# A change to a kernel

A Trainium2 kernel in Tile for eight cores. Each change is traced through the code before it is run; then its result is given, and at the end why.

## The inputs

From the reference program:

~~~python
D_MODEL = 2048
BATCH = 1
SEQ = 256
DEPTH = 1
N_MEM = 256
EPS = 1e-5
D_MIX = D_MODEL
D_A = D_MIX // 2
D_B = D_MIX - D_A
CHUNK = 128
A_GROUPS = 8
A_GROUP_DIM = D_A // A_GROUPS
HEAD_DIM = 64
B_Q_HEADS = D_B // HEAD_DIM
B_KV_HEADS = 2
B_GROUP = B_Q_HEADS // B_KV_HEADS
WINDOW = 128
BLOCK = 128
X_HEADS = 4
X_HEAD_DIM = D_MODEL // X_HEADS
D_FF = 5632
IN_COLS = 2 * D_A + D_B + 2 * B_KV_HEADS * HEAD_DIM
NEG = -1e30
kernel_name = "hybrid_sgu_swa_sink_macaron_layer"
_drawn_inputs = setup_float32
def setup_float32(seed: int = 0) -> dict:
    key = jax.random.key(0)
    ks = jax.random.split(key, 32)
    L, D, F = DEPTH, D_MODEL, D_FF
    def nrm(k, shape, scale):
        return jax.random.normal(k, shape, dtype=jnp.float32) * scale
    def gain(k, shape):
        return 1.0 + 0.05 * jax.random.normal(k, shape, dtype=jnp.float32)
    return {
        "x": nrm(ks[0], (BATCH, SEQ, D), 1.0),
        "mem": nrm(ks[1], (BATCH, N_MEM, D), 1.0),
        "g_ffn1": gain(ks[2], (L, D)),
        "w1_gate": nrm(ks[3], (L, D, F), D ** -0.5),
        "w1_up": nrm(ks[4], (L, D, F), D ** -0.5),
        "w1_down": nrm(ks[5], (L, F, D), F ** -0.5),
        "g_mix": gain(ks[6], (L, D)),
        "w_in": nrm(ks[7], (L, D, IN_COLS), D ** -0.5),
        "g_v": gain(ks[8], (L, D_A)),
        "w_s": nrm(ks[9], (L, A_GROUPS, CHUNK, CHUNK), 0.5 * CHUNK ** -0.5),
        "b_s": 1.0 + 0.1 * jax.random.normal(ks[10], (L, A_GROUPS, CHUNK), dtype=jnp.float32),
        "sinks": nrm(ks[11], (L, B_Q_HEADS), 0.5),
        "g_a_out": gain(ks[12], (L, D_A)),
        "g_b_out": gain(ks[13], (L, D_B)),
        "w_out": nrm(ks[14], (L, D_MIX, D), D_MIX ** -0.5),
        "g_x": gain(ks[15], (L, D)),
        "g_mem": gain(ks[16], (L, D)),
        "w_xq": nrm(ks[17], (L, D, D), D ** -0.5),
        "w_xkv": nrm(ks[18], (L, D, 2 * D), D ** -0.5),
        "w_xo": nrm(ks[19], (L, D, D), D ** -0.5),
        "g_ffn2": gain(ks[20], (L, D)),
        "w2_gate": nrm(ks[21], (L, D, F), D ** -0.5),
        "w2_up": nrm(ks[22], (L, D, F), D ** -0.5),
        "w2_down": nrm(ks[23], (L, F, D), F ** -0.5),
        "g_final": gain(ks[24], (D,)),
    }
def setup_float32(seed=0):
    import zlib
    import numpy as np
    out = dict(_drawn_inputs(seed))
    spreads = {}
    factors = {'g_v': 7.448, 'sinks': 4.316, 'g_x': 8.0, 'g_mem': 8.0, 'g_ffn2': 3.952}
    for name, (base, spread) in spreads.items():
        noise = np.random.default_rng([zlib.crc32(name.encode()), seed]).standard_normal(out[name].shape)
        drawn = base * np.exp(spread * noise) if base else spread * noise
        out[name] = __import__('jax').numpy.asarray(drawn.astype(out[name].dtype))
    for name, factor in factors.items():
        out[name] = (out[name] * factor).astype(out[name].dtype)
    return out
def setup_inputs():
    return {k: jnp.asarray(v).astype(jnp.bfloat16) for k, v in setup_float32(0).items()}
~~~

## The kernel

This version passes the check below. Parts that the changes do not touch are left out, as marked.

~~~python
import ml_dtypes
import numpy as np
import concourse.tile as tile
import concourse.bass as bass
from concourse import mybir
from concourse.masks import make_identity
BF = mybir.dt.bfloat16
FP = mybir.dt.float16
F32 = mybir.dt.float32
C8 = ("core_a", "core_b", "hbm")
C4 = ("core_a", "core_b")
AF = mybir.ActivationFunctionType
# ... lines 13 to 34 left out
class K:
    def __init__(self, tc, ins, outs):
        self.tc, self.nc, self.ins, self.out = tc, tc.nc, ins, outs[0]
    def ps(self, shape, dt=F32, name="bank"):
        return self.pp.tile(shape, dt, tag="b", name=name)
    def wload(self, out, in_):
        d = self.nc.sync.dma_start(out=out, in_=in_)
        q = self.wq
        if len(q) >= self.depth:
            self.tc.add_manual_dep(
                d.ins, q[-self.depth].ins.name,
                mybir.DependencyInfo(mybir.DependencyClass.Sync, mybir.DependencyReason.DATA),
                reason="queue depth")
        q.append(d)
        if self.gate is not None:
            self.tc.add_manual_dep(
                d.ins, self.gate.ins.name,
                mybir.DependencyInfo(mybir.DependencyClass.Sync, mybir.DependencyReason.DATA),
                reason="paced load")
            self.gate = None
        return d
# ... lines 56 to 64 left out
    def diag(self, col, n, name):
        d = self.tmp.tile([128, n, 128], F32, tag="diag", name=name)
        for i in range(n):
            self.nc.vector.tensor_scalar(out=d[:, i], in0=self.identF, scalar1=col[:, i:i + 1], scalar2=None, op0=ALU.mult)
        return d
    def bcast(self, d, n, out):
        p = self.ps([128, n * 128])
        self.nc.tensor.matmul(p[:], self.onesF[:], d[:].rearrange("p a b -> p (a b)"), start=True, stop=True)
        self.nc.vector.tensor_copy(out, p[:])
    def send(self, out, in_, pat="R p f -> S p R f", rearrange=False):
        cc = self.cc
        s = cc.sems[self.nsem]
        self.nsem += 1
        kw = {"rearrange": pat} if rearrange else {"repeat": pat}
        inc = cc.remote_dma_broadcast_einops(out, in_, remote_sem=s, **kw)
        return (s, inc, out)
    def recv(self, tok):
        s, inc, out = tok
        self.cc.wait_inc(s, inc, acquire=[out])
    FT = (320, 448, 576, 0, 128, 256)
    def load_gu(self, w, gate, up):
        g = gate[0].rearrange("(k p) f -> p k f", p=128)
        u = up[0].rearrange("(k p) f -> p k f", p=128)
        ks = self.gu_groups
        for a, b in ks:
            self.wload(w[:, a:b, 1024:1408], g[:, a:b, 320:704])
            self.wload(w[:, a:b, 576:1024], u[:, a:b, 256:704])
        for a, b in ks:
            self.wload(w[:, a:b, 256:576], g[:, a:b, 0:320])
            self.wload(w[:, a:b, 0:256], u[:, a:b, 0:256])
    def gu_cols(self, j, x):
        f = self.FT[j]
# ... lines 97 to 107 stand in the diff
        nc.vector.tensor_tensor(out=t[0:rows], in0=gate, in1=rsb[0:rows], op=ALU.mult)
        s = tmp.tile([128, 256], F32, tag="gs", name="gs")
        nc.scalar.activation(s[0:rows], t[0:rows], AF.Silu)
        u = tmp.tile([128, 256], F32, tag="gup", name="gup")
        upr = rsb[128 - rows:128]
        nc.vector.tensor_tensor(out=u[0:rows], in0=up, in1=upr, op=ALU.mult)
        nc.vector.tensor_tensor(out=dst, in0=s[0:rows], in1=u[0:rows], op=ALU.mult)
    def gate_up(self, w, rhs, korder, rsb_fn, split, mid=None, done=None, order=(0, 1), late=None):
        nc = self.nc
        rsb = None
        for pos, c in enumerate(order):
            njs = (3, 2)[c]
            banks = [self.ps([128, 2, 256], name="gu") for _ in range(njs)]
            tail = self.ps([128, 256], name="gut") if c == 1 else None
            def mm(j, ki):
                k = korder[ki]
# ... lines 124 to 130 stand in the diff
            for ki in range(split):
                for j in range(njs):
                    mm(j, ki)
                if tail is not None:
                    mmt(ki)
                if pos == 0 and ki == 3 and mid is not None:
                    mid()
            if rsb is None:
                rsb = rsb_fn()
            elif late is not None:
                late()
            for j in range(njs):
                for ki in range(split, 16):
                    mm(j, ki)
                a = self.acts.tile([128, 256], FP, tag="act%d" % (3 * c + j), name="act")
                self.act_piece(banks[j][:, 0], banks[j][:, 1], 128, rsb, a[:])
                done(3 * c + j, a)
            if tail is not None:
                for ki in range(split, 16):
                    mmt(ki)
                a = self.acts.tile([64, 256], FP, tag="act5", name="act")
                self.act_piece(tail[0:64], tail[64:128], 64, rsb, a[:])
                done(5, a)
    def down_steps(self, wd, wdt, order):
        for j in order:
            for r in range(8):
                if j < 5:
                    yield j, self.actall[j][:, r], wd[:, r, j]
                else:
                    yield 5, self.actall[5][0:64, r], wdt[:, r]
    def fill(self, ns):
        while ns > 0 and self.fillers:
            try:
                ns -= next(self.fillers[0])
            except StopIteration:
                self.fillers.pop(0)
    def build(self):
        tc, nc, ins = self.tc, self.nc, self.ins
# ... lines 169 to 175 stand in the diff
        mm, V, S, P = nc.tensor.matmul, nc.vector, nc.scalar, nc.gpsimd
        W1 = big.tile([128, 16, 1408], BF, tag="gu", name="W1")
        WD1 = big.tile([128, 5, 2048], BF, tag="wd", name="WD1")
        WD1t = big.tile([64, 2048], BF, tag="wdt", name="WD1t")
        xT = big.tile([128, 16, 256], FP, tag="t8a", name="xT")
        xn = big.tile([128, 2, 2048], BF, tag="t8b", name="xn")
        win_t = big.tile([128, 16, 576], BF, tag="win", name="win_t")
        self.actall = [rb.tile([128, 8, 256], FP, name="actall%d" % j) for j in range(6)]
        H0 = [rb.tile([128, 8, 256], FP, name="H0%d" % i) for i in range(2)]
        H1 = [rb.tile([128, 8, 256], FP, name="H1%d" % i) for i in range(2)]
        ssma = rb.tile([128, 8, 2], F32, name="ssma")
        ss1a = [rb.tile([128, 8, 1], F32, name="ss1a%d" % i) for i in range(2)]
        ssva = [rb.tile([128, 8, 1], F32, name="ssva%d" % i) for i in range(2)]
        ssya = [rb.tile([128, 8, 2], F32, name="ssya%d" % i) for i in range(2)]
# ... lines 190 to 193 left out
        F, Pall = H0, H0[1][:, :, 0:256]
        Kall, Vall, parts, Mall = self.actall[2:4], self.actall[0:2], self.actall[0:2], self.actall[4:6]
        gsA = sm.tile([16, 128], BF, name="gsA")
        gsB = sm.tile([11, 128], BF, name="gsB")
        x = ins["x"][0]
        nc.gpsimd.dma_start(out=gsA[:], in_=ins["g_ffn1"].rearrange("a (k p) -> (a k) p", p=128))
        for c in range(2):
            nc.sync.dma_start(out=xn[:, 0, c * 1024:(c + 1) * 1024], in_=x[0:128, c * 1024:(c + 1) * 1024])
            nc.scalar.dma_start(out=xn[:, 1, c * 1024:(c + 1) * 1024], in_=x[128:256, c * 1024:(c + 1) * 1024])
        identF = sm.tile([128, 128], F32, name="identF")
        make_identity(nc, identF[:])
        identF = identF[:]
        self.identF = identF
        identB = sm.tile([128, 128], BF, name="identB")
# ... lines 208 to 213 stand in the diff
        P.memset(onesB[:], 1.0)
        self.nhalf = sm.tile([128, 4], F32, name="nhalf")
        P.memset(self.nhalf[:], -0.5)
        self.junk = sm.tile([128, 1], F32, name="junk")
        self.load_gu(W1, ins["w1_gate"], ins["w1_up"])
        mo = sm.tile([128, 2, 256], BF, name="mo")
        self.wload(mo[:], ins["mem"][0].rearrange("(h p) f -> p h f", p=128)[:, :, bass.ds(pid * 256, 256)])
        xo = sm.tile([128, 2, 256], BF, name="xo")
        self.wload(xo[:], x.rearrange("(h p) f -> p h f", p=128)[:, :, bass.ds(pid * 256, 256)])
        for r, n, nm in ((0, 2, "g_mem"), (2, 2, "g_mix"), (4, 2, "g_x"), (6, 2, "g_ffn2"), (8, 1, "g_v"), (9, 1, "g_a_out"), (10, 1, "g_b_out")):
            nc.gpsimd.dma_start(out=gsB[r:r + n], in_=ins[nm].rearrange("a (k p) -> (a k) p", p=128))
        wsn = sm.tile([128, 128], BF, name="wsn")
        nc.gpsimd.dma_start(out=wsn[:], in_=ins["w_s"][0, 0])
        bsb = sm.tile([128, 128], BF, name="bsb")
        nc.gpsimd.dma_start(out=bsb[:], in_=ins["b_s"][0].to_broadcast([128, 128]))
        gfb = sm.tile([128, 256], BF, name="gfb")
# ... lines 230 to 242 stand in the diff
        V.tensor_copy(gT[:, 0:16], gp[:])
        gmem, gmix, gx, gf2 = gT[:, 16:18], gT[:, 18:20], gT[:, 20:22], gT[:, 22:24]
        gv, ga, gb = gT[:, 24:25], gT[:, 25:26], gT[:, 26:27]
        def transposes(k0, on_act):
            p = self.ps([128, 4, 256], BF, name="tp")
            for kk in range(4):
                for h in range(2):
                    nc.tensor.transpose(p[:, kk, h * 128:(h + 1) * 128], xn[:, h, (k0 + kk) * 128:(k0 + kk + 1) * 128], identB[:])
            if not on_act:
                V.tensor_tensor(out=xT[:, k0:k0 + 4], in0=p[:], in1=gT[:, k0:k0 + 4].unsqueeze(2).to_broadcast([128, 4, 256]), op=ALU.mult)
            else:
                for kk in range(4):
                    S.activation(xT[:, k0 + kk], p[:, kk], AF.Copy, scale=gT[:, k0 + kk:k0 + kk + 1])
# ... lines 256 to 262 stand in the diff
        st = {}
        def mid1():
            for h in range(2):
                j1 = sm.tile([128, 2048], BF, tag="hgx", name="j1")
                S.activation(j1[:], xn[:, h], AF.Square, accum_out=ssx[:, h:h + 1])
            st["d"] = self.diag(self.rs_col(ssx[:], 2, 1.0 / 2048, "rsx"), 2, "dx")
        mp = sm.tile([128, 2, 256], FP, tag="qT", name="mp")
        def rsb1():
            self.bcast(st["d"], 2, rs1b[:])
            return rs1b
        def prep():
# ... lines 274 to 279 stand in the diff
                    nc.tensor.transpose(mop[:, j, h * 128:(h + 1) * 128], mo[:, h, j * 128:(j + 1) * 128], identB[:])
            for j in range(2):
                V.tensor_scalar(out=mp[:, j], in0=mop[:, j], scalar1=gmem[:, j:j + 1], scalar2=None, op0=ALU.mult)
            ssm = sm.tile([128, 2], F32, name="ssm")
            for h in range(2):
# ... lines 285 to 295 stand in the diff
            for g in range(2):
                V.tensor_copy(maskS[:, g, 0:256], tab[:, 0:256])
                V.tensor_scalar(out=maskS[:, g, 256:257], in0=sinkb[:, g:g + 1], scalar1=8.0, scalar2=None, op0=ALU.mult)
        with tc.collective(replica_groups=G, shared_outs=[t[:] for t in shared], sems=44) as cc:
            self.cc = cc
            acts = {}
            self.gate_up(W1, lambda k: xT[:, k], list(range(16)), rsb1, 8, mid1, acts.__setitem__, (0, 1), prep)
            self.depth = 3
            kvraw = big.tile([128, 16, 256], BF, tag="t8b", name="kvraw")
            for a in range(0, 16, 8):
                self.wload(kvraw[:, a:a + 8], win[:, a:a + 8, 3072:3328])
            for dst, i in ((128, 1), (0, 0), (320, 2)):
                for a in range(0, 16, 8):
# ... lines 309 to 351 stand in the diff
            down(0)
            V.tensor_copy(win_t[:, :, 256:320], kvraw[:, :, bass.ds((pidv // 4) * 64 + 128, 64)])
# ... lines 354 to 364 stand in the diff
            gu_ = [sm.tile([128, 128], FP, name="gu%d" % h) for h in range(2)]
            gvn = [sm.tile([128, 128], F32, name="gvn%d" % h) for h in range(2)]
            yg = [sm.tile([128, 2, 128], FP, tag="hg", bufs=4, name="yg") for _ in range(2)]
            D = [dict(), dict()]
            def win_v(h):
# ... lines 370 to 376 stand in the diff
                c = (0, 320, 448)[i]
                for k in range(16):
                    mm(D[h]["z"][:, i], win_t[:, k, c:c + 128], H0[h][:, k // 2, (k % 2) * 128:(k % 2 + 1) * 128], start=k == 0, stop=k == 15)
            def rs1(h):
                self.recv(ts1[h])
                r = D[h]["r1"] = self.rs_sum(ss1a[h], 1, 2048, "r1%d" % h)
                D[h]["d1"] = self.diag(r, 1, "d1")
            def rs1bc(h):
                r1b = D[h]["r1b"] = sm.tile([128, 128], F32, name="r1b%d" % h)
                self.bcast(D[h]["d1"], 1, r1b[:])
            def evac_v(h):
                zv, r1 = D[h]["zv"], D[h]["r1"]
                V.tensor_scalar(out=vs[h][:], in0=zv[:, 128:192], scalar1=r1[:, 0:1], scalar2=None, op0=ALU.mult)
# ... lines 390 to 401 left out
                D[h]["sp"] = [self.ps([128, 257], name="sp") for _ in range(2)]
# ... lines 403 to 409 left out
            def softmax(h):
                n = 128 * (h + 1)
                sp = D[h]["sp"]
# ... lines 413 to 420 left out
            def expn(h):
                n = 128 * (h + 1)
                sp = D[h]["sp"]
                mx, den, pr, pn = D[h]["sm"]
                for g in range(2):
                    S.activation(pr[:, g, 0:n + 1], sp[g][:, 0:n + 1], AF.Exp, scale=0.125, bias=mx[:, g:g + 1], accum_out=den[:, g:g + 1])
                V.reciprocal(den[:], den[:])
                for g in range(2):
                    V.tensor_scalar(out=pn[:, g, 0:n], in0=pr[:, g, 0:n], scalar1=den[:, g:g + 1], scalar2=None, op0=ALU.mult)
                D[h]["pn"] = pn
# ... lines 431 to 438 left out
            def av(h):
# ... lines 440 to 445 left out
                sq = D[h]["sq"] = tmp.tile([128, 2, 128], BF, tag="sqy", bufs=2, name="sqy")
                S.activation(sq[:, 1], op[:], AF.Square)
            def gate1(h):
                self.recv(D[h]["tsv"])
                rv = self.rs_sum(ssva[h], 1, 1024, "rv%d" % h)
                vn = D[h]["vn"] = tmp.tile([128, 128], FP, tag="vn", bufs=2, name="vn")
                V.tensor_scalar(out=vn[:], in0=gvn[h][:], scalar1=rv[:, 0:1], scalar2=None, op0=ALU.mult)
# ... lines 453 to 460 left out
            def ysend(h):
                D[h]["ty"] = self.send(H1[h][:], yg[h][:].rearrange("p a b -> p (a b)"))
                sq = D[h]["sq"]
                S.activation(sq[:, 0], D[h]["ya"][:], AF.Square)
            def ssy(h):
                sp = self.ps([128, 2], name="ssyp")
# ... lines 467 to 472 left out
            def kv(i):
                if i == 2:
                    for t in st["tm"][0:2]:
                        self.recv(t)
                p = self.ps([128, 256], name="kvp")
                for k in range(16):
                    mm(p[:], wxkv[:, k, i * 128:(i + 1) * 128], Mall[k % 2][:, k // 2], start=k == 0, stop=k == 15)
                    yield 131
                V.tensor_tensor(out=kvs[:, i], in0=p[:], in1=rsmb[:], op=ALU.mult)
                if i < 2:
                    tK[i] = self.send(Kall[i][:], kvs[:, i])
                else:
                    tV[i - 2] = self.send(Vall[i - 2][:], kvs[:, i])
            def vw(hd):
                if hd == 0:
                    for i in range(2):
                        self.recv(tV[i])
                p = self.ps([128, 2, 256], name="vwp")
                for mt in range(2):
                    for d in range(4):
                        r, j = 2 * hd + d // 2, d % 2
# ... lines 494 to 511 stand in the diff
            mask_mm(0)
# ... lines 513 to 523 stand in the diff
            evac_v(1)
# ... lines 525 to 543 stand in the diff
            self.fill(600)
            av(1)
            ysend(1)
# ... lines 547 to 614 stand in the diff
            for i in range(2):
                self.recv(tK[i])
                nc.sync.dma_start(out=Kown[:, :, i], in_=Kall[i][:, bass.ds((pid // 2) * 2, 2), :])
            self.recv(tq)
            Hx = H0[0]
# ... lines 620 to 630 stand in the diff
            xs = self.ps([128, 256], name="xs")
            for m in range(4):
                mm(xs[:], qT[:, m], Kown[:, m // 2, m % 2], start=m == 0, stop=m == 3)
            self.recv(ts2)
            r2 = self.rs_sum(ss2a, 1, 2048, "r2")
            sc2 = sm.tile([128, 1], F32, name="sc2")
            V.tensor_scalar(out=sc2[:], in0=r2[:], scalar1=512.0 ** -0.5, scalar2=None, op0=ALU.mult)
            mx2 = sm.tile([128, 1], F32, name="mx2")
            V.tensor_reduce(out=mx2[:], in_=xs[:], axis=AX.X, op=ALU.max)
            nb2 = sm.tile([128, 1], F32, name="nb2")
            V.tensor_scalar(out=nb2[:], in0=mx2[:], scalar1=sc2[:, 0:1], scalar2=-1.0, op0=ALU.mult, op1=ALU.mult)
            pe2 = tmp.tile([128, 256], F32, tag="sc", name="pe2")
            dn2 = sm.tile([128, 1], F32, name="dn2")
# ... lines 644 to 650 stand in the diff
                nc.tensor.transpose(pp2[:, mt], pb2[:, mt * 128:(mt + 1) * 128], identH[:])
            pT2 = sm.tile([128, 256], FP, name="pT2")
# ... lines 653 to 701 stand in the diff
            for i, (j, a, w) in enumerate(steps[:cut]):
                if i % 8 == 0:
                    self.recv(toks[j])
                for h in range(2):
                    mm(dn[:, h], a[:, h * 128:(h + 1) * 128], w, start=i == 0 and h == 0, stop=False, skip_group_check=True)
            for j in order[3:]:
                self.recv(toks[j])
            tf = []
            for h in range(2):
                for i, (j, a, w) in enumerate(steps[cut:]):
                    mm(dn[:, h], a[:, h * 128:(h + 1) * 128], w, start=False, stop=i == 23, skip_group_check=True)
                h4 = tmp.tile([128, 256], F32, tag="h4", name="h4")
                V.scalar_tensor_tensor(out=h4[:], in0=dn[:, h], scalar=0.5, in1=h3n[:, h], op0=ALU.mult, op1=ALU.add)
                pay = sm.tile([128, 256], FP, name="pay%d" % h)
                ssf = sm.tile([128, 1], F32, name="ssf%d" % h)
                V.tensor_tensor(out=pay[:], in0=h4[:], in1=gfb[:], op=ALU.mult)
                sq4 = tmp.tile([128, 256], BF, tag="sq4", name="sq4")
                S.activation(sq4[:], h4[:], AF.Square, accum_out=ssf[:])
                tf.append((self.send(F[h][:], pay[:]), self.send(ssfa[h][:], ssf[:])))
            for h in range(2):
                self.recv(tf[h][1])
                rf = self.rs_sum(ssfa[h], 1, 2048, "rf%d" % h)
                self.recv(tf[h][0])
# ... lines 725 to 747 stand in the diff
        return self.rs_col(s[:], n, 1.0 / width, name)
def kernel(tc, ins, outs):
    k = K(tc, ins, outs)
    with tc.sbuf_pool(name="big", bufs=1) as k.big, tc.sbuf_pool(name="sm", bufs=1) as k.sm, \
            tc.sbuf_pool(name="tmp", bufs=1) as k.tmp, tc.sbuf_pool(name="rb", bufs=1) as k.rb, \
            tc.psum_pool(name="pp", bufs=8) as k.pp:
        k.acts = k.sm
        with tc.manual_schedule():
            k.build()
~~~

## The check

Each version is built for the chip and then run in the instruction-level simulator with its race detector on. The run must end, and the outputs must be finite and agree with the reference within bounds. A version can fail by a data race, a semaphore race, a deadlock, NaN or inf, wrong values, a read of memory that it has not written, or a refusal by the build. The simulator fills memory that was never written with NaN and refuses most reads of bytes that still belong to an earlier tile. Tile gives a tile its slot at its first write; tiles of one tag take their slots in the order in which the code first writes them, while other ready work may be reordered; a deadlock over slots is found when the kernel is built.

## Change 1, to the kernel above

~~~diff
--- before.py
+++ after.py
@@ -97,11 +97,13 @@
         if x == 0:
             return f + 256 if f < 320 else f + 704
         return f if f < 256 else f + 320
-    def load_down(self, wd, wdt, w):
+    def load_down(self, wd, wdt, w, order):
         v = w[0].rearrange("(r f) c -> f r c", r=8)
-        for j in range(5):
-            self.wload(wd[:, :, j, :], v[self.FT[j]:self.FT[j] + 128])
-        self.wload(wdt[:], v[256:320])
+        for j in order:
+            if j < 5:
+                self.wload(wd[:, :, j, :], v[self.FT[j]:self.FT[j] + 128])
+            else:
+                self.wload(wdt[:], v[256:320])
     def act_piece(self, gate, up, rows, rsb, dst):
         nc, tmp = self.nc, self.tmp
         t = tmp.tile([128, 256], F32, tag="gt", name="gt")
@@ -124,7 +126,9 @@
                 st, sp = ki == 0, ki == 15
                 for x in range(2):
                     f = self.gu_cols(3 * c + j, x)
-                    nc.tensor.matmul(banks[j][:, x], w[:, k, f:f + 128], rhs(k), start=st and x == 0, stop=sp, skip_group_check=True)
+                    i = nc.tensor.matmul(banks[j][:, x], w[:, k, f:f + 128], rhs(k), start=st and x == 0, stop=sp, skip_group_check=True)
+                    if ki == 0 and j == 0:
+                        self.first = i
             def mmt(ki):
                 k = korder[ki]
                 nc.tensor.matmul(tail[:], w[:, k, 512:640], rhs(k), start=ki == 0, stop=ki == 15)
@@ -169,7 +173,7 @@
         pid = nc.sync.partition_id()
         pidv = nc.vector.partition_id()
         self.wq, self.depth, self.nsem = [], 6, 0
-        self.fillers, self.gate = [], None
+        self.fillers, self.gate, self.warm = [], None, 24
         self.gu_groups = [(0, 2), (2, 4), (4, 8), (8, 12), (12, 16)]
         tab_d = nc.inline_tensor(_tables(), name="ktab")
         big, sm, tmp, rb = self.big, self.sm, self.tmp, self.rb
@@ -208,6 +212,8 @@
         V.tensor_copy(identB[:], identF)
         identH = sm.tile([128, 128], FP, name="identH")
         V.tensor_copy(identH[:], identF)
+        ident2 = sm.tile([128, 128], BF, name="ident2")
+        V.tensor_scalar(out=ident2[:], in0=identF, scalar1=2.0, scalar2=None, op0=ALU.mult)
         self.onesF = sm.tile([128, 128], F32, name="onesF")
         P.memset(self.onesF[:], 1.0)
         onesB = sm.tile([128, 1], BF, name="onesB")
@@ -230,13 +236,18 @@
         nc.gpsimd.dma_start(out=gfb[:], in_=ins["g_final"][:].unsqueeze(0).to_broadcast([128, 256]))
         sinkb = sm.tile([128, 2], BF, name="sinkb")
         nc.gpsimd.dma_start(out=sinkb[:], in_=ins["sinks"][:, :].to_broadcast([128, 2]))
-        tab = sm.tile([128, 384], BF, name="tab")
+        tab = sm.tile([128, 384], BF, tag="tab", name="tab")
         nc.gpsimd.dma_start(out=tab[:], in_=tab_d[:, :])
         wdv = ins["w1_down"][0]
         for j in range(5):
             self.wload(WD1[:, j], wdv[self.FT[j]:self.FT[j] + 128])
         self.wload(WD1t[:], wdv[256:320])
         win = ins["w_in"][0].rearrange("(k p) f -> p k f", p=128)
+        zero = sm.tile([128, 128], BF, tag="tab", name="zero")
+        V.memset(zero[:], 0.0)
+        wu = self.ps([128, 128], name="wu")
+        for _ in range(self.warm):
+            mm(wu[:], zero[:], zero[:], start=True, stop=True)
         gT = sm.tile([128, 27], F32, name="gT")
         gp = self.ps([128, 16], BF)
         nc.tensor.transpose(gp[:], gsA[:], identB[0:16, 0:16])
@@ -256,7 +267,6 @@
         for k0 in range(0, 16, 4):
             transposes(k0, (k0 // 4) % 2 == 1)
         rs1b = sm.tile([128, 256], F32, tag="rsb", name="rs1b")
-        h0 = sm.tile([128, 2, 256], F32, tag="hA", name="h0")
         wsT = sm.tile([128, 128], FP, name="wsT")
         maskS = sm.tile([128, 2, 257], BF, name="maskS")
         ssx = sm.tile([128, 2], F32, name="ssx")
@@ -274,6 +284,7 @@
             gp2 = self.ps([128, 11], BF)
             nc.tensor.transpose(gp2[:], gsB[:], identB[0:11, 0:11])
             V.tensor_copy(gT[:, 16:27], gp2[:])
+            V.tensor_scalar(out=gT[:, 18:20], in0=gT[:, 18:20], scalar1=0.5, scalar2=None, op0=ALU.mult)
             mop = self.ps([128, 2, 256], BF)
             for j in range(2):
                 for h in range(2):
@@ -285,11 +296,6 @@
                 j2 = tmp.tile([128, 256], BF, tag="sq4", name="j2")
                 S.activation(j2[:], mo[:, h], AF.Square, accum_out=ssm[:, h:h + 1])
             st["tm"] = [self.send(Mall[j][:], mp[:, j]) for j in range(2)] + [self.send(ssma[:], ssm[:])]
-            xop = self.ps([128, 2, 256], BF)
-            for j in range(2):
-                for h in range(2):
-                    nc.tensor.transpose(xop[:, j, h * 128:(h + 1) * 128], xo[:, h, j * 128:(j + 1) * 128], identB[:])
-            S.copy(h0[:], xop[:])
             wp = self.ps([128, 128], BF)
             nc.tensor.transpose(wp[:], wsn[:], identB[:])
             V.tensor_tensor(out=wsT[:], in0=wp[:], in1=tab[:, 256:384], op=ALU.mult)
@@ -309,43 +315,58 @@
                     self.wload(win_t[:, a:a + 8, dst:dst + 128], win[:, a:a + 8, bass.ds(pid * 128 + 1024 * i, 128)])
             wxkv = W1[:, :, 640:1152]
             xkv = ins["w_xkv"][0].rearrange("(k p) f -> p k f", p=128)
-            for i in (1, 0):
+            wout = big.tile([128, 16, 256], BF, tag="t8a", name="wout")
+            wxo = W1[:, :, 1152:1408]
+            def load_xkv(i):
                 for a in range(0, 16, 8):
                     self.wload(wxkv[:, a:a + 8, i * 256:(i + 1) * 256], xkv[:, a:a + 8, bass.ds(pid * 256 + 2048 * i, 256)])
+            def load_o(dst, nm):
+                for a in range(0, 16, 8):
+                    self.wload(dst[:, a:a + 8], ins[nm][0].rearrange("(k p) f -> p k f", p=128)[:, a:a + 8])
             h1 = sm.tile([128, 2, 256], F32, tag="hB", name="h1")
-            hg1 = [sm.tile([128, 256], FP, tag="hg", bufs=4, name="hg") for _ in range(2)]
+            hg1 = [sm.tile([128, 2, 128], FP, tag="hg", bufs=4, name="hg") for _ in range(2)]
             part = [sm.tile([128, 8, 256], FP, tag="hgx" if h else "part", name="part") for h in range(2)]
             t1, ts1, tpart = {}, {}, {}
-            def dmm(banks, h, m, k):
-                w = WD1t[:, m * 128:(m + 1) * 128] if k == 5 else WD1[:, k, m * 128:(m + 1) * 128]
+            def dmm(banks, h, b, k):
+                w = WD1t[:, b * 512:(b + 1) * 512] if k == 5 else WD1[:, k, b * 512:(b + 1) * 512]
                 a = acts[k][0:64] if k == 5 else acts[k]
-                mm(banks[m // 4][:, m % 4], w, a[:, h * 128:(h + 1) * 128], start=k == 0 and m % 4 == 0, stop=k == 5, skip_group_check=True)
+                mm(banks[b][:], a[:, h * 128:(h + 1) * 128], w, start=k == 0, stop=k == 5)
             def dsum(h):
-                sl = slice(h * 128, (h + 1) * 128)
                 self.recv(tpart[h])
-                dn = self.ps([128, 2, 128], name="dn")
+                T = self.ps([128, 2, 128], name="dnT")
+                for j in range(2):
+                    js = slice(j * 128, (j + 1) * 128)
+                    mm(T[:, j], xo[:, h, js], ident2[:], start=True, stop=False)
+                    for r in range(8):
+                        first = mm(T[:, j], parts[h][:, r, js], identH[:], start=False, stop=r == 7)
+                V.tensor_scalar(out=hg1[h][:, 0], in0=T[:, 0], scalar1=gmix[:, 0:1], scalar2=None, op0=ALU.mult)
+                S.activation(hg1[h][:, 1], T[:, 1], AF.Copy, scale=gmix[:, 1:2])
+                t1[h] = self.send(H0[h][:], hg1[h][:].rearrange("p a b -> p (a b)"))
+                N = self.ps([128, 256], name="dnN")
+                mm(N[:], ident2[:], xo[:, h], start=True, stop=False)
                 for r in range(8):
-                    mm(dn[:].rearrange("p a b -> p (a b)"), identH[:], parts[h][:, r], start=r == 0, stop=r == 7)
-                V.scalar_tensor_tensor(out=h1[:, :, sl], in0=dn[:], scalar=0.5, in1=h0[:, :, sl], op0=ALU.mult, op1=ALU.add)
-                t1[h] = self.scaled_send(h1, gmix, sl, hg1[h], H0[h][:, :, 0:256])
-                ts1[h] = self.ss_send(h1, sl, onesB, ss1a[h])
+                    mm(N[:], identH[:], parts[h][:, r], start=False, stop=r == 7)
+                sq = tmp.tile([128, 256], BF, tag="sq4", name="sq")
+                c = sm.tile([128, 1], F32, tag="ssc", bufs=2, name="ssc")
+                S.activation(sq[:], N[:], AF.Square, scale=0.5, accum_out=c[:])
+                ts1[h] = self.send(ss1a[h][:], c[:])
+                V.tensor_scalar(out=h1[:, h], in0=N[:], scalar1=0.5, scalar2=None, op0=ALU.mult)
+                return first
             def down(h, hook=None):
-                banks = [self.ps([128, 4, 128], name="dp") for _ in range(4)]
+                banks = [self.ps([128, 512], name="dp") for _ in range(4)]
                 for k in range(3):
-                    for m in range(16):
-                        dmm(banks, h, m, k)
+                    for b in range(4):
+                        dmm(banks, h, b, k)
                 if hook is not None:
                     hook(-1)
                 for b in range(4):
                     for k in range(3, 6):
-                        for m in range(4 * b, 4 * b + 4):
-                            dmm(banks, h, m, k)
-                    src = banks[b][:].rearrange("p a b -> p (a b)")
+                        dmm(banks, h, b, k)
                     dst = part[h][:, 2 * b:2 * b + 2].rearrange("p a b -> p (a b)")
                     if b % 2 == 0:
-                        S.copy(dst, src)
+                        S.copy(dst, banks[b][:])
                     else:
-                        V.tensor_copy(dst, src)
+                        V.tensor_copy(dst, banks[b][:])
                     if hook is not None:
                         hook(b)
                 tpart[h] = self.send(parts[h][:], part[h][:], "R p S f -> S p R f", True)
@@ -354,11 +375,15 @@
             for i in range(2):
                 V.tensor_copy(win_t[:, :, 448 + i * 64:512 + i * 64], kvraw[:, :, bass.ds((pidv // 4) * 64, 64)])
             self.preload(AF.Gelu)
+            self.recv(st["tm"][2])
+            dm = self.diag(self.rs_sum(ssma, 2, 2048, "rsm"), 2, "dm")
+            rsmb = sm.tile([128, 256], F32, name="rsmb")
             def hook1(b):
+                if b == -1:
+                    self.bcast(dm, 2, rsmb[:])
                 if b == 0:
                     dsum(0)
             down(1, hook1)
-            rsmb = sm.tile([128, 256], F32, name="rsmb")
             kvs = sm.tile([128, 4, 256], FP, name="kvs")
             zsb = [sm.tile([128, 3, 128], FP, name="zsb%d" % h) for h in range(2)]
             vs = [sm.tile([128, 64], FP, name="vs%d" % h) for h in range(2)]
@@ -370,7 +395,8 @@
                 self.recv(t1[h])
                 zv = D[h]["zv"] = self.ps([128, 192], name="zv")
                 for k in range(16):
-                    mm(zv[:], H0[h][:, k // 2, (k % 2) * 128:(k % 2 + 1) * 128], win_t[:, k, 128:320], start=k == 0, stop=k == 15)
+                    last = mm(zv[:], H0[h][:, k // 2, (k % 2) * 128:(k % 2 + 1) * 128], win_t[:, k, 128:320], start=k == 0, stop=k == 15)
+                return last
             def win_z(h, i):
                 if i == 0:
                     D[h]["z"] = self.ps([128, 3, 128], name="z")
@@ -494,18 +520,14 @@
                         mm(p[:, mt], Vall[j][:, r, mt * 128:(mt + 1) * 128], wxo[:, 2 * r + j], start=d == 0, stop=d == 3)
                         yield 131
                 S.copy(VW[:, 2 * hd:2 * hd + 2], p[:])
-            def mem_rs():
-                self.recv(st["tm"][2])
-                D[0]["dm"] = self.diag(self.rs_sum(ssma, 2, 2048, "rsm"), 2, "dm")
-            mem_rs()
-            self.bcast(D[0]["dm"], 2, rsmb[:])
             win_v(0)
             rs1(0)
             win_z(0, 0)
             rs1bc(0)
             evac_v(0)
             win_z(0, 1)
-            dsum(1)
+            self.gate = dsum(1)
+            load_xkv(1)
             evac_u(0)
             win_z(0, 2)
             evac_qk(0)
@@ -513,11 +535,14 @@
             scores(0)
             softmax(0)
             VW = big.tile([128, 8, 256], BF, tag="t8c", name="VW")
-            wxo = W1[:, :, 1152:1408]
-            self.fillers = [kv(i) for i in (2, 3, 0, 1)]
-            self.fill(1500)
+            self.fillers = [kv(i) for i in (2, 3)]
+            self.fill(1000)
             gate1(0)
-            win_v(1)
+            self.gate = win_v(1)
+            load_xkv(0)
+            load_o(wout, "w_out")
+            load_o(wxo, "w_xo")
+            self.fillers += [kv(i) for i in (0, 1)]
             rs1(1)
             win_z(1, 0)
             rs1bc(1)
@@ -525,19 +550,19 @@
             evac_u(1)
             win_z(1, 1)
             win_z(1, 2)
+            expn(0)
             evac_qk(1)
             mask_mm(1)
             gate2(0)
-            expn(0)
             self.fill(400)
             scores(1)
             ptrans(0)
             softmax(1)
-            gate1(1)
+            expn(1)
             self.fill(800)
             av(0)
             ysend(0)
-            expn(1)
+            gate1(1)
             self.fill(700)
             gate2(1)
             ptrans(1)
@@ -547,68 +572,57 @@
             ssy(0)
             self.fill(600)
             ssy(1)
-            wout = big.tile([128, 16, 256], BF, tag="t8a", name="wout")
             wxq = big.tile([128, 16, 512], BF, tag="wd", name="wxq")
             wxqv = ins["w_xq"][0].rearrange("(k p) f -> p k f", p=128)
-            for dst, nm in ((wout, "w_out"), (wxo, "w_xo")):
-                for a in range(0, 16, 8):
-                    self.wload(dst[:, a:a + 8], ins[nm][0].rearrange("(k p) f -> p k f", p=128)[:, a:a + 8])
-            for a in range(0, 16, 4):
-                self.wload(wxq[:, a:a + 4], wxqv[:, a:a + 4])
             W2 = W1
             w2g, w2u = [ins[n][0].rearrange("(k p) f -> p k f", p=128) for n in ("w2_gate", "w2_up")]
             gr = [(0, 4), (4, 8), (8, 12), (12, 16)]
             h2 = sm.tile([128, 2, 256], F32, tag="hA", name="h2")
+            h2h = sm.tile([128, 2, 256], FP, tag="hg3", name="h2h")
             hgx = sm.tile([128, 8, 256], FP, tag="hgx", name="hgx")
             ss2c = sm.tile([128, 8, 1], F32, name="ss2c")
             W = [dict(), dict()]
             self.fillers += [vw(i) for i in range(4)]
             def wo_mm(h):
                 self.recv(D[h]["ty"])
-                wp = W[h]["wp"] = self.ps([128, 4, 128], name="wp")
+                wp = W[h]["wp"] = self.ps([128, 2, 256], name="wp")
                 for ab in range(2):
-                    for m in range(2):
-                        for r in range(8):
-                            last = mm(wp[:, 2 * ab + m], wout[:, ab * 8 + r, m * 128:(m + 1) * 128], H1[h][:, r, ab * 128:(ab + 1) * 128], start=r == 0, stop=r == 7)
+                    for r in range(8):
+                        last = mm(wp[:, ab], H1[h][:, r, ab * 128:(ab + 1) * 128], wout[:, ab * 8 + r], start=r == 0, stop=r == 7)
                 return last
-            def wo_rs(h):
+            def wo_ev(h):
                 self.recv(D[h]["tsy"])
-                W[h]["d"] = self.diag(self.rs_sum(ssya[h], 2, 1024, "ry%d" % h), 2, "dy")
-            def wo_ev(h):
-                sl = slice(h * 128, (h + 1) * 128)
+                ry = self.rs_sum(ssya[h], 2, 1024, "ry%d" % h)
                 wp = W[h]["wp"]
-                ryb = tmp.tile([128, 2, 128], F32, tag="ryb", name="ryb")
-                self.bcast(W[h]["d"], 2, ryb[:].rearrange("p a b -> p (a b)"))
-                ua = tmp.tile([128, 2, 2, 128], F32, tag="sc", name="ua")
-                for ab in range(2):
-                    V.tensor_tensor(out=ua[:, ab], in0=wp[:, 2 * ab:2 * ab + 2], in1=ryb[:, ab].unsqueeze(1).to_broadcast([128, 2, 128]), op=ALU.mult)
-                V.tensor_tensor(out=ua[:, 0], in0=ua[:, 0], in1=ua[:, 1], op=ALU.add)
-                V.tensor_tensor(out=h2[:, :, sl], in0=ua[:, 0], in1=h1[:, :, sl], op=ALU.add)
+                t = tmp.tile([128, 256], F32, tag="h4", name="h2t")
+                V.scalar_tensor_tensor(out=t[:], in0=wp[:, 0], scalar=ry[:, 0:1], in1=h1[:, h], op0=ALU.mult, op1=ALU.add)
+                V.scalar_tensor_tensor(out=h2h[:, h], in0=wp[:, 1], scalar=ry[:, 1:2], in1=t[:], op0=ALU.mult, op1=ALU.add)
+                W[h]["t"], W[h]["ry"] = t, ry
+            def wo_tr(h):
+                hp = self.ps([128, 2, 128], FP, name="hp")
+                for j in range(2):
+                    nc.tensor.transpose(hp[:, j], h2h[:, h, j * 128:(j + 1) * 128], identH[:])
                 dst = hgx[:].rearrange("p (s two) f -> p s two f", two=2)[:, :, h]
-                for j in range(2):
-                    src = h2[:, j, sl].unsqueeze(1).to_broadcast([128, 4, 128])
-                    if j == 0:
-                        V.tensor_scalar(out=dst[:, :, 0:128], in0=src, scalar1=gx[:, 0:1], scalar2=None, op0=ALU.mult)
-                    else:
-                        S.activation(dst[:, :, 128:256], src, AF.Copy, scale=gx[:, 1:2])
+                V.tensor_scalar(out=dst[:, :, 0:128], in0=hp[:, 0].unsqueeze(1).to_broadcast([128, 4, 128]), scalar1=gx[:, 0:1], scalar2=None, op0=ALU.mult)
+                S.activation(dst[:, :, 128:256], hp[:, 1].unsqueeze(1).to_broadcast([128, 4, 128]), AF.Copy, scale=gx[:, 1:2])
             def wo_ss(h):
-                c = self.ss_col(h2, slice(h * 128, (h + 1) * 128), onesB)
+                V.scalar_tensor_tensor(out=h2[:, h], in0=W[h]["wp"][:, 1], scalar=W[h]["ry"][:, 1:2], in1=W[h]["t"][:], op0=ALU.mult, op1=ALU.add)
+                sq = tmp.tile([128, 256], BF, tag="sq4", name="sq")
+                c = sm.tile([128, 1], F32, tag="ssc", bufs=2, name="ssc")
+                S.activation(sq[:], h2h[:, h], AF.Square, accum_out=c[:])
                 V.tensor_copy(ss2c[:].rearrange("p (s two) f -> p s two f", two=2)[:, :, h, 0], c[:, 0:1].to_broadcast([128, 4]))
             wo_mm(0)
-            wo_rs(0)
-            self.fill(600)
             wo_ev(0)
             self.gate = wo_mm(1)
-            for a, b in gr:
-                self.wload(W2[:, a:b, 256:576], w2g[:, a:b, 0:320])
-                self.wload(W2[:, a:b, 0:256], w2u[:, a:b, 0:256])
-            wo_rs(1)
-            self.fill(600)
+            for a in range(0, 16, 4):
+                self.wload(wxq[:, a:a + 4], wxqv[:, a:a + 4])
+            wo_tr(0)
+            wo_ss(0)
             wo_ev(1)
-            self.fill(2800)
-            wo_ss(0)
+            self.fill(1500)
+            wo_tr(1)
+            tq = self.send(H0[0][:, :, 0:256], hgx[:], "R p S f -> S p R f", True)
             wo_ss(1)
-            tq = self.send(H0[0][:, :, 0:256], hgx[:], "R p S f -> S p R f", True)
             ts2 = self.send(ss2a[:], ss2c[:], "R p S f -> S p R f", True)
             self.fill(1e9)
             Kown = sm.tile([128, 2, 2, 256], FP, tag="part", name="Kown")
@@ -620,11 +634,12 @@
             qp = self.ps([128, 4, 128], name="qp")
             for m in range(4):
                 for k in range(16):
-                    last = mm(qp[:, m], wxq[:, k, m * 128:(m + 1) * 128], Hx[:, k // 2, (k % 2) * 128:(k % 2 + 1) * 128], start=k == 0, stop=k == 15)
-            self.gate = last
-            for a, b in gr:
-                self.wload(W2[:, a:b, 1024:1408], w2g[:, a:b, 320:704])
-                self.wload(W2[:, a:b, 576:1024], w2u[:, a:b, 256:704])
+                    q = mm(qp[:, m], wxq[:, k, m * 128:(m + 1) * 128], Hx[:, k // 2, (k % 2) * 128:(k % 2 + 1) * 128], start=k == 0, stop=k == 15)
+                if m == 0:
+                    self.gate = q
+                    for a, b in gr:
+                        self.wload(W2[:, a:b, 256:576], w2g[:, a:b, 0:320])
+                        self.wload(W2[:, a:b, 0:256], w2u[:, a:b, 0:256])
             qT = sm.tile([128, 4, 128], FP, tag="qT", name="qT")
             V.tensor_copy(qT[:, 0:2], qp[:, 0:2])
             S.copy(qT[:, 2:4], qp[:, 2:4])
@@ -644,7 +659,7 @@
             S.activation(pe2[:], xs[:], AF.Exp, scale=sc2[:, 0:1], bias=nb2[:, 0:1], accum_out=dn2[:])
             V.reciprocal(dn2[:], dn2[:])
             self.preload(AF.Silu)
-            pb2 = sm.tile([128, 256], FP, name="pb2")
+            pb2 = sm.tile([128, 256], FP, tag="pb2", name="pb2")
             V.tensor_scalar(out=pb2[:], in0=pe2[:], scalar1=dn2[:, 0:1], scalar2=None, op0=ALU.mult)
             pp2 = self.ps([128, 2, 128], FP, name="pp2")
             for mt in range(2):
@@ -653,49 +668,58 @@
             V.tensor_copy(pT2[:], pp2[:].rearrange("p a b -> p (a b)"))
             tP = self.send(Pall, pT2[:])
             self.recv(tP)
-            cp = self.ps([128, 2, 256], name="cp")
-            Pv = Pall.rearrange("p (h two) (m t) -> p h two m t", two=2, m=2)
-            h3 = sm.tile([128, 2, 256], F32, tag="hB", name="h3")
-            hg3 = [sm.tile([128, 256], FP, tag="hg3", bufs=2, name="hg3") for _ in range(2)]
-            t3 = []
-            for m in range(2):
-                n = 0
-                for hd in range(4):
-                    for mt in range(2):
-                        mm(cp[:, m], VW[:, 2 * hd + mt, m * 128:(m + 1) * 128], Pv[:, hd, :, mt], start=n == 0, stop=n == 7)
-                        n += 1
-                V.tensor_tensor(out=h3[:, m], in0=cp[:, m], in1=h2[:, m], op=ALU.add)
-                V.tensor_scalar(out=hg3[m][:], in0=h3[:, m], scalar1=gf2[:, m:m + 1], scalar2=None, op0=ALU.mult)
+            h3h = sm.tile([128, 2, 256], FP, tag="pb2", name="h3h")
+            h3n = sm.tile([128, 2, 256], F32, tag="hB", name="h3n")
+            hg3 = [sm.tile([128, 256], FP, tag="hg", bufs=4, name="hg3") for _ in range(2)]
+            cps, t3 = [], []
+            def cp_mm(m):
+                cp = self.ps([128, 2, 128], name="cp")
+                cps.append(cp)
+                for h in range(2):
+                    for n in range(8):
+                        hd, mt = n // 2, n % 2
+                        mm(cp[:, h], Pall[:, 2 * hd + h, mt * 128:(mt + 1) * 128], VW[:, n, m * 128:(m + 1) * 128], start=n == 0, stop=n == 7)
+                V.tensor_tensor(out=h3h[:, :, m * 128:(m + 1) * 128], in0=cp[:], in1=h2[:, :, m * 128:(m + 1) * 128], op=ALU.add)
+            def cp_tr(m):
+                hp = self.ps([128, 2, 128], FP, name="hp3")
+                for h in range(2):
+                    nc.tensor.transpose(hp[:, h], h3h[:, h, m * 128:(m + 1) * 128], identH[:])
+                V.tensor_scalar(out=hg3[m][:], in0=hp[:].rearrange("p a b -> p (a b)"), scalar1=gf2[:, m:m + 1], scalar2=None, op0=ALU.mult)
                 t3.append(self.send(H1[m][:], hg3[m][:]))
+            cp_mm(0)
+            cp_mm(1)
+            cp_tr(0)
+            cp_tr(1)
             ss3 = sm.tile([128, 2], F32, name="ss3")
             for h in range(2):
-                c = self.ss_col(h3, slice(h * 128, (h + 1) * 128), onesB)
-                V.tensor_copy(ss3[:, h:h + 1], c[:, 0:1])
+                sq = tmp.tile([128, 256], BF, tag="sq4", name="sq")
+                S.activation(sq[:], h3h[:, h], AF.Square, accum_out=ss3[:, h:h + 1])
             ts3 = self.send(ss3a[:], ss3[:])
-            h3p = self.ps([128, 2, 256], name="h3p")
-            for h in range(2):
-                for j in range(2):
-                    nc.tensor.transpose(h3p[:, h, j * 128:(j + 1) * 128], h3[:, j, h * 128:(h + 1) * 128], identF)
-            h3n = sm.tile([128, 2, 256], F32, tag="hA", name="h3n")
-            S.copy(h3n[:], h3p[:])
+            for m in range(2):
+                ms = slice(m * 128, (m + 1) * 128)
+                V.tensor_tensor(out=h3n[:, :, ms], in0=cps[m][:], in1=h2[:, :, ms], op=ALU.add)
             WD2 = big.tile([128, 8, 5, 256], BF, tag="win", name="WD2")
             WD2t = big.tile([64, 8, 256], BF, tag="wdt", name="WD2t")
-            self.load_down(WD2, WD2t, ins["w2_down"])
             for m in range(2):
                 self.recv(t3[m])
             rs3b = sm.tile([128, 256], F32, tag="rsb", name="rs3b")
             def mid3():
+                self.gate = self.first
+                for a, b in gr:
+                    self.wload(W2[:, a:b, 1024:1408], w2g[:, a:b, 320:704])
+                    self.wload(W2[:, a:b, 576:1024], w2u[:, a:b, 256:704])
+                self.load_down(WD2, WD2t, ins["w2_down"], order)
                 self.recv(ts3)
                 st["d3"] = self.diag(self.rs_sum(ss3a, 2, 2048, "r3"), 2, "d3")
             def rsb3():
                 self.bcast(st["d3"], 2, rs3b[:])
                 return rs3b
+            order = (3, 4, 5, 0, 1, 2)
             ko = [2 * r for r in range(8)] + [2 * r + 1 for r in range(8)]
             toks = {}
             def act_send(j, a):
                 toks[j] = self.send(self.actall[j][0:64] if j == 5 else self.actall[j][:], a[:])
             self.gate_up(W2, lambda k: H1[k % 2][:, k // 2], ko, rsb3, 8, mid3, act_send, (1, 0))
-            order = (3, 4, 5, 0, 1, 2)
             cut = 24
             steps = list(self.down_steps(WD2, WD2t, order))
             dn = self.ps([128, 2, 256], name="dn")
@@ -725,23 +749,6 @@
                 ob = big.tile([128, 8, 256], BF, tag="t8b" if h == 0 else "t8c", name="ob")
                 V.tensor_scalar(out=ob[:], in0=F[h][:, :, 0:256], scalar1=rf[:, 0:1], scalar2=None, op0=ALU.mult)
                 (nc.sync if h == 0 else nc.scalar).dma_start(out=self.out[0, h * 128:(h + 1) * 128, :], in_=ob[:].rearrange("p a b -> p (a b)"))
-    def scaled_send(self, h, g, sl, hg, dst):
-        for j in range(2):
-            self.nc.vector.tensor_scalar(out=hg[:, j * 128:(j + 1) * 128], in0=h[:, j, sl], scalar1=g[:, j:j + 1], scalar2=None, op0=ALU.mult)
-        return self.send(dst, hg[:])
-    def ss_col(self, h, sl, onesB):
-        nc = self.nc
-        sq = self.tmp.tile([128, 2, 128], BF, tag="sq", name="sq")
-        nc.scalar.activation(sq[:], h[:, :, sl], AF.Square)
-        p = self.ps([128, 1], name="ssp")
-        for j in range(2):
-            nc.tensor.matmul(p[:], sq[:, j], onesB[:], start=j == 0, stop=j == 1)
-        return p
-    def ss_send(self, h, sl, onesB, dst):
-        p = self.ss_col(h, sl, onesB)
-        c = self.sm.tile([128, 1], F32, tag="ssc", bufs=2, name="ssc")
-        self.nc.vector.tensor_copy(c[:], p[:])
-        return self.send(dst[:], c[:])
     def rs_sum(self, ssall, n, width, name):
         s = self.sm.tile([128, n], F32, name=name + "_s")
         self.nc.vector.tensor_reduce(out=s[:], in_=ssall[:].rearrange("p r n -> p n r"), axis=AX.X, op=ALU.add)
~~~

### Trace

1. Hunks in order.
- `load_down` takes `order`.
- `mm` in `gate_up` keeps `self.first`.
- `self.warm = 24` is added.
- `ident2` (BF, 2·I) is added in `sm`.
- `tab` gets `tag="tab"`. A new tile `zero` takes the same tag. `wu` takes a bank of PSUM tag "b" and receives 24 matmuls.
- `h0` goes. In `prep`, `gT[:, 18:20]` is halved and the `xo` transposes go.
- `wout` moves up, and the helpers `load_xkv` and `load_o` are added. `dmm`, `dsum` and `down` become token-major.
- `rsmb` is made before `down(1)`, and its broadcast runs in the hook.
- `win_v` and `dsum` return instructions for `self.gate`, and fillers and loads are re-timed.
- The `wo_*` functions become token-major, with `h2h` on tag "hg3".
- W2's first loads are gated on `qp`. Its second loads and the `w2_down` loads move into `mid3`.
- `pb2` and `h3h` share tag "pb2", and `h3n` takes "hB". The unused helpers go.

2. `load_down` with `order = (3, 4, 5, 0, 1, 2)`: j=3 loads `v[0:128]`, j=5 loads `v[256:320]` into `wdt`, j=2 loads `v[576:704]`. All six pieces are still covered. `order` is assigned before `gate_up` calls `mid3`, so the closure finds it.

3. `ident2[:]` is written by `V.tensor_scalar(... scalar1=2.0 ...)` from `identF` before any use, and BF represents 2.0 exactly.

4. The warm-up block. The pool is opened as `tc.sbuf_pool(name="sm", bufs=1)`, and neither `tab` nor `zero` passes `bufs`, so tag "tab" has one slot. `tab` is first written by `nc.gpsimd.dma_start(out=tab[:], in_=tab_d[:, :])` and takes that slot. `V.memset(zero[:], 0.0)` is the first write of `zero` and needs the slot back, so every accessor of `tab` must have finished.
Who still reads `tab`? `prep` has `V.tensor_tensor(out=wsT[:], in0=wp[:], in1=tab[:, 256:384], op=ALU.mult)` and `V.tensor_copy(maskS[:, g, 0:256], tab[:, 0:256])` for g = 0 and 1. `prep` is passed to `gate_up` as `late` and runs at pos 1, far below the memset.

5. Could reordering let those reads go ahead of the memset? The `wsT` read needs `wp`, a `self.ps` tile on tag "b". `wu` is also on tag "b" and comes before `gp`, `tp`, the `gu` banks and `wp` in the code. Tiles of one tag are first written in code order, so `wp` cannot be written until `wu` has been. The first write of `wu` is `mm(wu[:], zero[:], zero[:], ...)`, which needs `zero`. The chain is therefore: `zero` waits for `tab` to be released, the release waits for the `wsT` read, that read waits for `wp`, `wp` waits behind `wu`, and `wu` waits for `zero`. Keeping plain program order on VectorE closes the cycle even sooner, since the memset stands ahead of the `tab` reads on the same in-order queue. No schedule escapes. It is a slot deadlock, found at build.

6. Algebra of the new `dsum`. T = 2·xoᵀ + Σ partsᵀ, and `gmix` is halved, so the payload is gmix·(x + ½Σ). N holds 2x + Σ. The Square uses `scale=0.5`, and `h1` takes 0.5·N. The values agree with the old form.
In bank T, j=1's `start=True` clears the bits of the whole bank. The Trainium skill's PSUM page says the clearing covers the 2 KiB bank but not the data. Group j=0 is already complete by then, so its sums stay.

7. `down`: each bank is [128, 512] F32, exactly 2 KiB, with one group per bank and `start=k == 0`. Four `dp` banks plus T, N and the `rsmb` broadcast fit in eight.

8. Loads of `wxkv`: `load_xkv(1)` fills columns 256:512, which `kv(2)` and `kv(3)` read. `load_xkv(0)` comes before the fillers `kv(0)` and `kv(1)` are appended. `wxo` and `wout` are loaded before `vw` and `wo_mm`. Each read follows its write in the code.

9. `wo_ev`: each `scalar_tensor_tensor` takes one PSUM tensor (`wp[:, ab]`) and one SBUF tensor, which is legal on VectorE. `h2h` is written before `wo_tr` reads it, and `h2` is written by `wo_ss` before `cp_mm` and `h3n` read it. The transposes into `hp` are FP in and FP out, 2-byte with even contiguous runs.

10. Tags of the late tiles. `h3h` follows `pb2`, whose last read is the `pp2` transposes above it. `h3n` on "hB" follows `h1`, last read in `wo_ev(1)`. "hg" with four buffers carries two `hg1`, two `yg` and two `hg3`, whose predecessors have been sent by then. None of these closes a cycle.

11. W2 in the second FFN. Before `gate_up` only columns 256:576 and 0:256 are loaded. The order is (1, 0), so pos 0 is c=1, with FT 0 and 128: gate columns are f+256 (256:384 and 384:512) and up columns are 0:128 and 128:256. Those are present. The tail reads `w[:, k, 512:640]`: 512:576 is gate 256:320, but 576:640 is up 256:320, which comes from `self.wload(W2[:, a:b, 576:1024], u...)`. That load now stands inside `mid3`, called `if pos == 0 and ki == 3` after `mmt(ki)`.
So `mmt(0)` to `mmt(3)`, with k = 0, 2, 4 and 6, come before the load in the code. The dependence becomes write-after-read, and those four matmuls take the old `w1_up` bytes in columns 576:640. From ki=4 on the new weights are read. The up half of `act5` is then a mix of two weight matrices on every core: finite and wrong. This is a second fault, and it would be met only at run time.

12. Weighing. The slot cycle of step 5 is certain on every schedule and is met while the kernel is built. The stale tail columns of step 11 would give wrong values, but only in a version that builds. The forecast is a deadlock at build over tag "tab", `zero` against `tab`, tied through PSUM tag "b", with wrong values as the alternative.

Verdict before the run: it deadlocks (chance of passing: 3 in 100).

### Result

The version deadlocked.

~~~text
concourse.bass_interp.DeadlockException: Deadlock detected!
Tile zero_214 (needed by I-215, InstMemset from kernel.py::247) is waiting for a slot of tag 'tab' of pool 'sm' (bufs=1); all of that tag's slots are held by tab_206.
Tile kvraw_569 (needed by I-570, InstDMACopy from kernel.py::41) is waiting for a slot of tag 't8b' of pool 'big' (bufs=1); all of that tag's slots are held by xn_119.
If the tiles on a line above must be live at the same time, raise bufs= for their tag or give some of them another tag.
Core 0, ins I-217, InstMatmult from kernel.py::250 deadlocked waiting for instruction I-215, InstMemset from kernel.py::247 to complete in instruction I-217
Core 0, ins I-218, InstMatmult from kernel.py::250 deadlocked waiting for instruction I-215, InstMemset from kernel.py::247 to complete in instruction I-218
Core 0, ins I-218, InstMatmult from kernel.py::250 deadlocked waiting for instruction I-217, InstMatmult from kernel.py::250 to start in instruction I-218
Core 0, ins I-219, InstMatmult from kernel.py::250 deadlocked waiting for instruction I-218, InstMatmult from kernel.py::250 to start in instruction I-219
Core 0, ins I-222, InstMatmult from kernel.py::250 deadlocked waiting for instruction I-215, InstMemset from kernels/t
~~~

## Trying a fix

Steps 4 and 5 found this: `zero_214`, written by memset I-215, waits for the one slot held by `tab_206`, and warm-up matmuls I-217 to I-219 queue behind it. `kvraw_569` behind `xn_119` is a follower. Step 11's early tail reads of columns 576:640 also need mending.

~~~diff
--- before.py
+++ after.py
@@ -244,5 +244,5 @@
         self.wload(WD1t[:], wdv[256:320])
         win = ins["w_in"][0].rearrange("(k p) f -> p k f", p=128)
-        zero = sm.tile([128, 128], BF, tag="tab", name="zero")
+        zero = sm.tile([128, 128], BF, tag="hg3", name="zero")
         V.memset(zero[:], 0.0)
         wu = self.ps([128, 128], name="wu")
@@ -641,4 +641,5 @@
                         self.wload(W2[:, a:b, 256:576], w2g[:, a:b, 0:320])
                         self.wload(W2[:, a:b, 0:256], w2u[:, a:b, 0:256])
+                        self.wload(W2[:, a:b, 576:640], w2u[:, a:b, 256:320])
             qT = sm.tile([128, 4, 128], FP, tag="qT", name="qT")
             V.tensor_copy(qT[:, 0:2], qp[:, 0:2])
@@ -708,5 +709,5 @@
                 for a, b in gr:
                     self.wload(W2[:, a:b, 1024:1408], w2g[:, a:b, 320:704])
-                    self.wload(W2[:, a:b, 576:1024], w2u[:, a:b, 256:704])
+                    self.wload(W2[:, a:b, 640:1024], w2u[:, a:b, 320:704])
                 self.load_down(WD2, WD2t, ins["w2_down"], order)
                 self.recv(ts3)
~~~

`zero` is now the first tile of "hg3"; `h2h` follows long after the warm-up matmuls, and its 1024 bytes cover the 256 of `zero`, so space does not grow. Columns 576:640 lie outside `wxkv` and `wxo`, so they load before the tail reads them; `mid3` keeps 640:1024. The remaining risk is a further fault in the re-timed loads, sends or PSUM banks that the build deadlock hid. Chance of passing: 84 in 100.

The patched version passed the check.

The run confirms that `zero` on tag "hg3" lets the build finish; the patched version was not run on a chip. The patch cures the deadlock, and the warm-up, the order (1, 0) and the gated loads stay. It gives up one wide W2 load per group, split at column 640. Giving `zero` a tag of its own should also cure it, for a little more space; that was not run. No run tested the W2 hunks alone, so their need rests on the code.

## Why change 1 failed

The rule that decides is that a tag has `bufs` slots, here one, and that a slot is held until the last use of its tile is done; the kernel's `bufs=1` gives the count and the message shows the wait. The wait becomes a cycle because the late readers in `prep` themselves come behind `zero`. Before the change `tab` was alone on its tag, so its late readers in `prep` held nothing back. That those readers hold the slot comes from the code, since the message names only the tiles.

For the tail, a read that stands before a load in the code takes the old bytes. Before the change, both halves of W2 were loaded ahead of `gate_up`.

On a chip. The build stops while the instructions are being ordered, so no program exists and nothing reaches a chip.

The trace in hindsight. Steps 4 and 5 decided it, and they hold.

Step 5's "the memset stands ahead of the `tab` reads on the same in-order queue" was not needed for the cycle. Step 10's "None of these closes a cycle" was argued briefly; the patched version keeps those tags and passed.

Step 11's second fault was never run by itself.

To carry over. When a new tile is given an existing tag in a pool with `bufs=1`, find the last use of the tile that holds the slot, including uses inside callbacks that run later, and check whether that use depends on the new tile, through its data, through an engine's queue order or through another tag's order. When loads move into a callback, check that no read ahead of the callback needs them.
